# A change to a kernel

A Trainium2 kernel in Tile for eight cores. Each change is traced through the code before it is run; then its result is given, and at the end why.

## The inputs

From the reference program:

~~~python
D_MODEL = 1024
BATCH = 1
SEQ = 1024
DEPTH = 1
HEAD_DIM = 64
D_SSM = D_MODEL
SSM_HEADS = D_SSM // HEAD_DIM
SSM_GROUPS = 4
SSM_STATE = 128
CONV_WIDTH = 4
CHUNK = 128
D_ATT = D_MODEL
ATT_HEADS = D_ATT // HEAD_DIM
Q_BLOCK = 128
D_MIX = D_SSM + D_ATT
D_CONV = D_SSM + 2 * SSM_GROUPS * SSM_STATE
D_IN_PROJ = D_SSM + D_CONV + SSM_HEADS + 3 * D_ATT
D_FF = 4 * D_MODEL
EPS = 1e-5
DT_MIN = 1e-3
DT_MAX = 1e-1
kernel_name = "hybrid_ssd_stickbreaking_trunk"
_first_inputs = setup_float32
_narrow_inputs = setup_float32
~~~

The reference program's inputs, by name, type and shape, before any split over the cores:

~~~text
x: bfloat16 [1, 1024, 1024]
norm_mix_g: bfloat16 [1, 1024]
w_in: bfloat16 [1, 1024, 6160]
conv_w: bfloat16 [1, 4, 2048]
conv_b: bfloat16 [1, 2048]
dt_bias: bfloat16 [1, 16]
a_log: bfloat16 [1, 16]
d_skip: bfloat16 [1, 16]
ssd_norm_g: bfloat16 [1, 1024]
att_norm_g: bfloat16 [1, 1024]
w_out: bfloat16 [1, 2048, 1024]
norm_mlp_g: bfloat16 [1, 1024]
w_up: bfloat16 [1, 1024, 4096]
w_down: bfloat16 [1, 4096, 1024]
final_norm_g: bfloat16 [1024]
~~~

## The kernel

This version passes the check below. Lines that stand in the diff are not repeated here, as marked.

~~~python
import concourse.bass as bass
import concourse.tile as tile
from concourse import mybir
from contextlib import ExitStack
BF = mybir.dt.bfloat16
FH = mybir.dt.float16
F32 = mybir.dt.float32
ACT = mybir.ActivationFunctionType
ALU = mybir.AluOpType
P = 128
EPS = 1e-5
GROUPS = [list(range(8))]
KB = 1024
def input_shard_spec():
    return {}
def kernel(tc: tile.TileContext, ins: dict, outs: list) -> None:
    nc = tc.nc
    PSUM = bass.MemoryType.PSUM
    x_d = ins["x"][0]
    w_in = ins["w_in"][0]
    out_d = outs[0][0]
    psp = nc.sync.partition_id()
    with ExitStack() as st:
        E = st.enter_context
        keep = E(tc.tile_pool(name="keep", bufs=1))
        arena = E(tc.tile_pool(name="arena", bufs=1))
        pmm = E(tc.tile_pool(name="pmm", bufs=2, space=PSUM))
        pbig = E(tc.tile_pool(name="pbig", bufs=2, space=PSUM))
        pacc = E(tc.tile_pool(name="pacc", bufs=1, space=PSUM))
        def mm(dtype=F32):
            return pmm.tile([P, 512], dtype, name="mm", tag="mm")
        def big():
            return pbig.tile([P, 1024], F32, name="big", tag="big")
        def acc():
            return pacc.tile([P, 1024], F32, name="acc", tag="acc")
        def at(name, shape, dtype, off):
            return arena.tile(shape, dtype, name=name, offset=off)
        def kt(name, shape, dtype):
            return keep.tile(shape, dtype, name=name)
        ident = kt("ident", [P, P], BF)
        idh = kt("idh", [P, P], FH)
        ones = kt("ones", [P, P], BF)
        nones = kt("nones", [P, P], FH)
        utri = kt("utri", [P, P], BF)
        slow = kt("slow", [P, P], BF)
        ntri = kt("ntri", [P, P], FH)
        smask = kt("smask", [P, P], FH)
        negm = kt("negm", [P, P], BF)
        mhalf = kt("mhalf", [P, 1], F32)
        cols = kt("cols", [P, 64], F32)
        stat = kt("stat", [P, 64], F32)
        rowc = kt("rowc", [16, P], BF)
        rows = kt("rows", [24, P], BF)
        rfin = kt("rfin", [P, 1], F32)
        rowg = kt("rowg", [8, P], BF)
        xown = kt("xown", [P, 1024], BF)
        gfin = kt("gfin", [P, 1024], BF)
        yrs = kt("yrs", [P, 8, P], BF)
        yra = kt("yra", [P, 8, P], BF)
        dtt = kt("dtt", [P, 8, 2], F32)
        dtb = kt("dtb", [P, 2], BF)
        alog = kt("alog", [P, 2], BF)
        aneg = kt("aneg", [P, 2], F32)
        dskip = kt("dskip", [P, 1], BF)
        aff = kt("aff", [P, 8, 2], F32)
        abf = kt("abf", [P, 8, 2], BF)
        dec = kt("dec", [P, 2, 16], F32)
        wout = at("wout", [P, 16, 1024], BF, 0)
        wup = [at(f"wup{k}", [P, 4096], BF, (32 + 8 * k) * KB) for k in range(5)]
        A0 = 72 * KB
        asend = at("asend", [P, 8, P], BF, A0)
        sp = [at(f"sp{h}", [P, 4608], FH, A0 + 2 * KB + h * 9 * KB) for h in range(2)]
        kTp = at("kTp", [P, 2, 1024], FH, A0 + 20 * KB)
        qT = at("qT", [P, 1024], FH, A0 + 24 * KB)
        vp = at("vp", [P, 8, 256], FH, A0 + 26 * KB)
        amt = [[at(f"am{h}{i}", [P, 1024], FH, A0 + (30 + 4 * h + 2 * i) * KB) for i in range(2)] for h in range(2)]
        nst = [[at(f"ns{h}{i}", [P, 1024], FH, A0 + (38 + 4 * h + 2 * i) * KB) for i in range(2)] for h in range(2)]
        U0 = 118 * KB
        u3 = [at(f"u{n}", [P, 1027], FH, U0 + n * 2112) for n in range(3)]
        junk = at("junk", [P, 1024], BF, U0 + 3 * 2112)
        junkv = at("junkv", [P, 1024], BF, A0)
        R0 = 129536
        hT = at("hT", [P, 8, 1024], FH, R0)
        wq, wk, wx, wb, wc, wz = [at(f"w{i}", [P, 8, P], BF, R0 + 16 * KB + i * 2048) for i in range(6)]
        wv = at("wv", [P, 8, 130], BF, R0 + 28 * KB)
        X0 = R0 + 28 * KB + 2080
        xt = [at(f"xt{i}", [P, 1024], BF, X0 + i * 2048) for i in range(8)]
        hx = [at(f"hx{i}", [P, 1024], FH, X0 + 16 * KB + i * 2048) for i in range(8)]
        def wsl(off, n=P):
            return w_in[:, bass.ds(off, n)].rearrange("(k p) c -> p k c", p=P)
        zT = at("zT", [P, 1024], FH, A0 + 30 * KB)
        nc.vector.memset(rowc[:], 0.0)
        nc.scalar.dma_start(rowg[:], ins["norm_mix_g"].rearrange("o (r c) -> (o r) c", c=P))
        for i in range(8):
            nc.sync.dma_start(xt[i][:], x_d[i * P:(i + 1) * P, :])
        cw = ins["conv_w"][0]
        cb = ins["conv_b"]
        gsel = psp // 2
        nc.sync.dma_start(wx[:], wsl(psp * 128 + 1024))
        nc.sync.dma_start(wv[:, :, 0:128], wsl(psp * 128 + 5136))
        nc.sync.dma_start(wv[:, :, 128:130], wsl(psp * 2 + 3072, 2))
        nc.sync.dma_start(rowc[0:4, :], cw[:, bass.ds(psp * 128, P)])
        nc.sync.dma_start(rowc[12:13, :], cb[:, bass.ds(psp * 128, P)])
# ... lines 104 to 115 stand in the diff
        nc.sync.dma_start(rows[8:16, :], ins["ssd_norm_g"].rearrange("o (r c) -> (o r) c", c=P))
        nc.sync.dma_start(rows[16:24, :], ins["att_norm_g"].rearrange("o (r c) -> (o r) c", c=P))
        for h in range(2):
            nc.sync.dma_start(dskip[h * 64:h * 64 + 64, :],
                              ins["d_skip"][:, bass.ds(psp * 2 + h, 1)].to_broadcast([64, 1]))
        for q in range(4):
            nc.sync.dma_start(wout[:, 4 * q:4 * q + 4, :],
                              ins["w_out"][0, 512 * q:512 * q + 512, :].rearrange("(k p) d -> p k d", p=P))
        for k in range(5):
            nc.sync.dma_start(wup[k][:], ins["w_up"][0, k * P:(k + 1) * P, :])
        nc.sync.dma_start(xown[:], x_d[bass.ds(psp * 128, P), :])
        nc.sync.dma_start(gfin[:], ins["final_norm_g"].rearrange("(o d) -> o d", o=1).to_broadcast([P, 1024]))
        def tri(t, val, pat, cm, op, fill):
# ... lines 129 to 208 stand in the diff
                for k in range(8):
                    nc.tensor.matmul(ps[:, 256 * i:256 * i + 130], hT[:, k, (b + i) * P:(b + i + 1) * P], wv[:, k, :],
                                     start=(k == 0), stop=(k == 7))
            pv = ps[:].rearrange("p (b w) -> p b w", w=256)
            nc.scalar.activation(dtt[:, b:b + 2, :], pv[:, :, 128:130], ACT.Copy)
# ... lines 214 to 238 stand in the diff
        Ed = at("Ed", [P, 8, 2, P], BF, S0 + 8 * KB)
        CBm = at("CBm", [P, 8, P], BF, S0 + 12 * KB)
        Btok = at("Btok", [P, 8, P], BF, S0 + 14 * KB)
        xdtp = at("xdtp", [P, 8, 256], BF, S0 + 16 * KB)
        prevp = at("prevp", [P, 8, 256], BF, S0 + 20 * KB)
# ... lines 244 to 426 stand in the diff
        x1 = at("x1", [P, 1024], F32, T0)
        ysq = at("ysq", [P, 8, P], BF, T0 + 4 * KB)
        xb = at("xb", [P, 1024], BF, T0 + 6 * KB)
        junk2 = at("junk2", [P, 1024], BF, T0 + 8 * KB)
        L0 = A0 + 32 * KB
        h2 = at("h2", [P, 8, P], BF, L0)
# ... lines 433 to 440 stand in the diff
            for r in range(8):
                nc.tensor.matmul(ps[:, 0:1], ysq[:, r, :], ones[:, 0:1], start=(r == 0), stop=(r == 7))
            rr = stat[:, 20 + half:21 + half]
            rms(ps[:, 0:1], rr)
            return rr
        rr = out_rms(yrs, 0)
        for q in range(2):
            ps = mm()
            sl = slice(512 * q, 512 * q + 512)
            for r in range(8):
                nc.tensor.matmul(ps[:], yrs[:, r, :], wout[:, r, sl], start=(r == 0), stop=(r == 7))
            nc.vector.scalar_tensor_tensor(x1[:, sl], ps[:], rr, xown[:, sl], ALU.mult, ALU.add)
        pas = []
        for q in range(2):
            ps = mm()
            sl = slice(512 * q, 512 * q + 512)
            for r in range(8):
                nc.tensor.matmul(ps[:], yra[:, r, :], wout[:, 8 + r, sl], start=(r == 0), stop=(r == 7))
            pas.append(ps)
            if q == 0:
                rr = out_rms(yra, 1)
        for q in range(2):
            sl = slice(512 * q, 512 * q + 512)
            nc.vector.scalar_tensor_tensor(xb[:, sl], pas[q][:], rr, x1[:, sl], ALU.mult, ALU.add)
            tp = pbig.tile([P, 2048], BF, name="bigt", tag="big")
            for b in range(4):
                k = 4 * q + b
                nc.tensor.transpose(tp[:, b * P:(b + 1) * P], xb[:, k * P:(k + 1) * P], ident[:])
            for b in range(4):
                k = 4 * q + b
                if b % 2 == 0:
                    nc.scalar.activation(h2[:, k, :], tp[:, b * P:(b + 1) * P], ACT.Copy, scale=col(24 + k))
                else:
                    nc.vector.tensor_scalar(h2[:, k, :], tp[:, b * P:(b + 1) * P], col(24 + k), None, ALU.mult)
        for q in range(2):
            sl = slice(512 * q, 512 * q + 512)
            nc.vector.scalar_tensor_tensor(x1[:, sl], pas[q][:], rr, x1[:, sl], ALU.mult, ALU.add)
        nc.scalar.activation(junk2[:], x1[:], ACT.Square, accum_out=stat[:, 24:25])
        rms(stat[:, 24:25], stat[:, 25:26])
        r2sq = stat[:, 28:29]
        nc.vector.tensor_tensor(r2sq, stat[:, 25:26], stat[:, 25:26], ALU.mult)
        for g in range(8):
            ps = mm()
            for b in range(4):
                f = 4 * g + b
                for k in range(8):
                    nc.tensor.matmul(ps[:, b * P:(b + 1) * P], wup[k][:, f * P:(f + 1) * P], h2[:, k, :],
                                     start=(k == 0), stop=(k == 7))
            r_ = rl[g % 2]
            nc.scalar.activation(r_[:], ps[:], ACT.Relu)
            nc.vector.tensor_tensor(u[:, 4 * g:4 * g + 4, :].rearrange("p f t -> p (f t)"), r_[:], r_[:], ALU.mult)
        every = at("every", [P, 8, 1024], BF, 32 * KB)
        everyr = at("everyr", [P, 8, 1], F32, 48 * KB)
        res = [at(f"res{i}", [P, 1024], BF, 49 * KB + i * 2 * KB) for i in range(8)]
        pieces = ((0, 512), (512, 896), (896, 1024))
        with tc.collective(replica_groups=GROUPS, shared_outs=[every[:], everyr[:]], sems=4) as cc:
            incs = []
            for i, (a, b) in enumerate(pieces):
                yd = mm()
                for f in range(32):
                    nc.tensor.matmul(yd[:, 0:b - a], u[:, f, :], wdn[f // 4][:, f % 4, a:b],
                                     start=(f == 0), stop=(f == 31))
                nc.vector.scalar_tensor_tensor(x1[:, a:b], yd[:, 0:b - a], r2sq, x1[:, a:b], ALU.mult, ALU.add)
                nc.vector.tensor_tensor(fin[:, a:b], x1[:, a:b], gfin[:, a:b], ALU.mult)
                incs.append(cc.remote_dma_broadcast_einops(every[:, :, a:b], fin[:, a:b], remote_sem=cc.sems[i],
                                                           repeat="R p f -> S p R f"))
                nc.scalar.activation(junk2[:, a:b], x1[:, a:b], ACT.Square, accum_out=stat[:, 30 + i:31 + i])
                if i == 1:
                    nc.vector.tensor_tensor(stat[:, 26:27], stat[:, 30:31], stat[:, 31:32], ALU.add)
            nc.vector.tensor_tensor(stat[:, 26:27], stat[:, 26:27], stat[:, 32:33], ALU.add)
            rms(stat[:, 26:27], rfin[:])
            incs.append(cc.remote_dma_broadcast_einops(everyr[:], rfin[:], remote_sem=cc.sems[3],
                                                       repeat="R p f -> S p R f"))
            for i, (a, b) in enumerate(pieces):
                cc.wait_inc(cc.sems[i], incs[i], acquire=[every[:, :, a:b]])
            cc.wait_inc(cc.sems[3], incs[3], acquire=[everyr[:]])
        for r in range(8):
            nc.vector.tensor_scalar(res[r][:], every[:, r, :], everyr[:, r, :], None, ALU.mult)
            (nc.sync if r % 2 == 0 else nc.scalar).dma_start(out_d[r * P:(r + 1) * P, :], res[r][:])
~~~

## The check

Each version is built for the chip and then run in the instruction-level simulator with its race detector on. The run must end, and the outputs must be finite and agree with the reference within bounds. A version can fail by a data race, a semaphore race, a deadlock, NaN or inf, wrong values, a read of memory that it has not written, or a refusal by the build. The simulator fills memory that was never written with NaN and refuses most reads of bytes that still belong to an earlier tile. Tile gives a tile its slot at its first write; tiles of one tag take their slots in the order in which the code first writes them, while other ready work may be reordered; a deadlock over slots is found when the kernel is built.

## Change 1, to the kernel above

~~~diff
--- before.py
+++ after.py
@@ -104,12 +104,12 @@
         nc.sync.dma_start(dtb[:], ins["dt_bias"][:, bass.ds(psp * 2, 2)].to_broadcast([P, 2]))
         nc.sync.dma_start(rowc[4:8, :], cw[:, bass.ds(gsel * 128 + 1024, P)])
         nc.sync.dma_start(rowc[8:12, :], cw[:, bass.ds(gsel * 128 + 1536, P)])
+        nc.sync.dma_start(wb[:], wsl(gsel * 128 + 2048))
         nc.sync.dma_start(wq[:], wsl(psp * 128 + 3088))
         nc.sync.dma_start(rowc[13:14, :], cb[:, bass.ds(gsel * 128 + 1024, P)])
         nc.sync.dma_start(rowc[14:15, :], cb[:, bass.ds(gsel * 128 + 1536, P)])
         nc.sync.dma_start(alog[:], ins["a_log"][:, bass.ds(psp * 2, 2)].to_broadcast([P, 2]))
         nc.sync.dma_start(wk[:], wsl(psp * 128 + 4112))
-        nc.sync.dma_start(wb[:], wsl(gsel * 128 + 2048))
         nc.sync.dma_start(wc[:], wsl(gsel * 128 + 2560))
         nc.sync.dma_start(wz[:], wsl(psp * 128))
         nc.sync.dma_start(rows[0:8, :], ins["norm_mlp_g"].rearrange("o (r c) -> (o r) c", c=P))
@@ -129,80 +129,62 @@
             nc.vector.memset(t[:], val)
             nc.gpsimd.affine_select(t[:], t[:], pattern=[[pat, P]], compare_op=op, fill=fill,
                                     base=0, channel_multiplier=cm)
-        nc.vector.memset(nones[:], -1.0)
-        tri(ident, 0.0, -1, 1, ALU.not_equal, 1.0)
-        nc.vector.memset(vp[:], 0.0)
-        nc.vector.tensor_copy(idh[:], ident[:])
-        nc.vector.memset(mhalf[:], -0.5)
-        tri(smask, 1.0, 1, -1, ALU.is_gt, 0.0)
-        tri(utri, 1.0, 1, -1, ALU.is_ge, 0.0)
-        tri(slow, 1.0, -1, 1, ALU.is_gt, 0.0)
-        tri(ntri, -1.0, -1, 1, ALU.is_ge, 0.0)
-        tri(negm, 0.0, 1, -1, ALU.is_gt, -1e30)
-        nc.vector.memset(ones[:], 1.0)
-        nc.vector.memset(kTp[0:64, 1, :], 0.0)
-        nc.vector.memset(kTp[64:128, 0, :], 0.0)
-        for u in u3:
-            nc.vector.memset(u[:, 0:3], 0.0)
-        warm = acc()
-        vpf = vp[:].rearrange("p a b -> p (a b)")
-        for i in range(22):
-            nc.tensor.matmul(warm[:, 0:512], nones[:], vpf[:, 0:512], start=True, stop=True)
         def col(i):
             return cols[:, i:i + 1]
         def rms(ss, dst, n=1):
             nc.vector.tensor_scalar(dst, ss, 1.0 / 1024, EPS, ALU.mult, ALU.add)
             nc.gpsimd.tensor_tensor(dst, dst, mhalf[:].to_broadcast([P, n]), ALU.pow)
-        def norm_half(c):
-            for i in range(4 * c, 4 * c + 4):
-                ss = stat[:, i:i + 1]
-                if i not in (1, 3):
-                    nc.scalar.activation(junk[:], xt[i][:], ACT.Square, accum_out=ss)
-                else:
-                    nc.vector.tensor_tensor_reduce(junkv[:], xt[i][:], xt[i][:], 1.0, 0.0, ALU.mult, ALU.add, accum_out=ss)
-                if i % 2 == 1:
-                    rms(stat[:, i - 1:i + 1], stat[:, 7 + i:9 + i], 2)
-                    for m in (i - 1, i):
-                        nc.vector.tensor_scalar(hx[m][:], xt[m][:], stat[:, 8 + m:9 + m], None, ALU.mult)
-        def trans_half(c):
-            tps = [pbig.tile([P, 2048], FH, name="bigh", tag="big") for _ in range(2)]
-            for b in range(4):
-                for k in range(8):
-                    o = (k % 4) * 512 + b * P
-                    nc.tensor.transpose(tps[k // 4][:, o:o + P], hx[4 * c + b][:, k * P:(k + 1) * P], idh[:])
+        def square(i, vector=False):
+            if vector:
+                nc.vector.tensor_tensor_reduce(junkv[:], xt[i][:], xt[i][:], 1.0, 0.0, ALU.mult, ALU.add,
+                                               accum_out=stat[:, i:i + 1])
+            else:
+                nc.scalar.activation(junk[:], xt[i][:], ACT.Square, accum_out=stat[:, i:i + 1])
+        def rstd(i):
+            rms(stat[:, i:i + 2], stat[:, 8 + i:10 + i], 2)
+        def norm(i):
+            nc.vector.tensor_scalar(hx[i][:], xt[i][:], stat[:, 8 + i:9 + i], None, ALU.mult)
+        def trans(tps, i):
+            for k in range(8):
+                o = (k % 4) * 512 + (i % 4) * P
+                nc.tensor.transpose(tps[k // 4][:, o:o + P], hx[i][:, k * P:(k + 1) * P], idh[:])
+        def trans_out(tps, c):
             for k in range(8):
                 src = tps[k // 4][:, (k % 4) * 512:(k % 4 + 1) * 512]
                 dst = hT[:, k, c * 512:(c + 1) * 512]
-                if k % 2 == 0:
+                if k in (1, 3, 5):
+                    nc.scalar.activation(dst, src, ACT.Copy, scale=col(16 + k))
+                else:
                     nc.vector.tensor_scalar(dst, src, col(16 + k), None, ALU.mult)
-                else:
-                    nc.scalar.activation(dst, src, ACT.Copy, scale=col(16 + k))
+        def tbuf():
+            return [pbig.tile([P, 2048], FH, name="bigh", tag="big") for _ in range(2)]
+        def chan_part(ps, w, c, ks):
+            for k in ks:
+                nc.tensor.matmul(ps[:], w[:, k, :], hT[:, k, c * 512:(c + 1) * 512], start=(k == 0), stop=(k == 7))
         def chan(w, c):
             ps = mm()
-            for k in range(8):
-                nc.tensor.matmul(ps[:], w[:, k, :], hT[:, k, c * 512:(c + 1) * 512], start=(k == 0), stop=(k == 7))
+            chan_part(ps, w, c, range(8))
             return ps
+        def u_out(n, c, ps, vector):
+            dst = u3[n][:, 3 + c * 512:3 + (c + 1) * 512]
+            if vector:
+                nc.vector.tensor_copy(dst, ps[:])
+            else:
+                nc.scalar.activation(dst, ps[:], ACT.Copy)
         xsT, BT, CT = [at(n, [P, 1024], FH, X0 + i * 2048) for i, n in enumerate(("xsT", "BT", "CT"))]
         ysend = at("ysend", [P, 8, P], BF, X0 + 6 * KB)
         ctas = [at("cta0", [P, 1024], FH, X0 + 8 * KB), at("cta1", [P, 1024], FH, U0 + 3 * 2112)]
         ctb = at("ctb", [P, 1024], FH, X0 + 10 * KB)
-        def u_half(n, w, c):
-            ps = chan(w, c)
-            dst = u3[n][:, 3 + c * 512:3 + (c + 1) * 512]
-            if n > 0 or c == 1:
-                nc.vector.tensor_copy(dst, ps[:])
-            else:
-                nc.scalar.activation(dst, ps[:], ACT.Copy)
-        def conv(n, d):
-            u, cta = u3[n], ctas[n % 2]
-            nc.vector.tensor_scalar(cta[:], u[:, 3:1027], col(4 * n + 3), col(12 + n), ALU.mult, ALU.add)
-            for i in range(3):
-                nc.vector.tensor_scalar(ctb[:], u[:, i:i + 1024], col(4 * n + i), None, ALU.mult)
-                nc.vector.tensor_tensor(cta[:], cta[:], ctb[:], ALU.add)
-            if n > 0:
-                nc.vector.tensor_copy(d[:, 0:1], sp[1][:, 0:1])
-            nc.scalar.activation(d[:], cta[:], ACT.Tanh)
-            nc.vector.scalar_tensor_tensor(d[:], d[:], 1.0, cta[:], ALU.add, ALU.mult)
+        def conv0(n):
+            nc.vector.tensor_scalar(ctas[n % 2][:], u3[n][:, 3:1027], col(4 * n + 3), col(12 + n), ALU.mult, ALU.add)
+        def conv(n, i):
+            cta = ctas[n % 2]
+            nc.vector.tensor_scalar(ctb[:], u3[n][:, i:i + 1024], col(4 * n + i), None, ALU.mult)
+            nc.vector.tensor_tensor(cta[:], cta[:], ctb[:], ALU.add)
+        def silu_t(n, d):
+            nc.scalar.activation(d[:], ctas[n % 2][:], ACT.Tanh)
+        def silu_m(n, d):
+            nc.vector.scalar_tensor_tensor(d[:], d[:], 1.0, ctas[n % 2][:], ALU.add, ALU.mult)
         def vdt(b):
             ps = mm()
             for i in range(2):
@@ -214,25 +196,97 @@
             for i in range(2):
                 nc.scalar.activation(vp[:, b + i, :].rearrange("p (a w) -> p a w", w=128)[:, :, 0:64],
                                      ps[:, 256 * i:256 * i + 128].rearrange("p (a w) -> p a w", w=64), ACT.Copy)
-        norm_half(0)
+        ET = mybir.EngineType
+        E(tc.manual_schedule(engines={ET.PE, ET.Activation, ET.DVE}))
+        nc.vector.memset(nones[:], -1.0)
+        nc.vector.memset(zT[:, 0:512], 0.0)
+        tri(ident, 0.0, -1, 1, ALU.not_equal, 1.0)
+        nc.vector.memset(mhalf[:], -0.5)
+        tri(smask, 1.0, 1, -1, ALU.is_gt, 0.0)
+        tri(utri, 1.0, 1, -1, ALU.is_ge, 0.0)
+        tri(slow, 1.0, -1, 1, ALU.is_gt, 0.0)
+        tri(ntri, -1.0, -1, 1, ALU.is_ge, 0.0)
+        tri(negm, 0.0, 1, -1, ALU.is_gt, -1e30)
+        nc.vector.memset(ones[:], 1.0)
+        nc.vector.memset(vp[:], 0.0)
+        for u_ in u3:
+            nc.vector.memset(u_[:, 0:3], 0.0)
+        nc.vector.tensor_copy(idh[:], ident[:])
+        warm = acc()
+        def warm_up(n):
+            for _ in range(n):
+                nc.tensor.matmul(warm[:, 0:512], nones[:], zT[:, 0:512], start=True, stop=True)
+        warm_up(6)
         pr = mm(BF)
         nc.tensor.transpose(pr[:, 0:8], rowg[:], ident[0:8, 0:8])
+        warm_up(9)
+        square(0)
+        square(1, True)
         nc.vector.tensor_copy(cols[:, 16:24], pr[:, 0:8])
-        norm_half(1)
-        trans_half(0)
-        u_half(0, wx, 0)
-        trans_half(1)
-        for b in (0, 2):
-            vdt(b)
-        u_half(0, wx, 1)
+        square(2)
+        rstd(0)
+        square(3, True)
+        norm(0)
+        norm(1)
+        rstd(2)
+        tps = tbuf()
+        trans(tps, 0)
+        trans(tps, 1)
+        nc.vector.memset(kTp[0:64, 1, :], 0.0)
+        norm(2)
+        norm(3)
+        trans(tps, 2)
+        trans(tps, 3)
+        square(4)
+        square(5)
+        rstd(4)
+        trans_out(tps, 0)
+        square(6)
+        square(7)
+        ps = chan(wx, 0)
+        u_out(0, 0, ps, False)
+        norm(4)
+        norm(5)
+        rstd(6)
+        nc.vector.memset(kTp[64:128, 0, :], 0.0)
+        vdt(0)
+        tps = tbuf()
+        trans(tps, 4)
+        trans(tps, 5)
+        norm(6)
+        norm(7)
+        vdt(2)
+        ps = chan(wb, 0)
+        u_out(1, 0, ps, False)
+        trans(tps, 6)
+        trans(tps, 7)
+        trans_out(tps, 1)
+        ps = chan(wq, 0)
+        nc.scalar.activation(qT[:, 0:512], ps[:], ACT.Copy, scale=0.125)
+        ps = chan(wx, 1)
+        u_out(0, 1, ps, True)
         pr = mm(BF)
         nc.tensor.transpose(pr[:, 0:16], rowc[:], ident[0:16, 0:16])
         nc.vector.tensor_scalar(cols[:, 0:16], pr[:, 0:16], 0.5, None, ALU.mult)
-        for b in (4, 6):
-            vdt(b)
-        conv(0, xsT)
+        ps = chan(wb, 1)
+        u_out(1, 1, ps, False)
+        conv0(0)
+        for i in range(3):
+            conv(0, i)
+        vdt(4)
+        vdt(6)
+        pr = mm(BF)
+        nc.tensor.transpose(pr[:, 0:24], rows[:], ident[0:24, 0:24])
         nc.vector.tensor_tensor(dtt[:], dtt[:], dtb[:].unsqueeze(1).to_broadcast([P, 8, 2]), ALU.add)
+        nc.vector.tensor_copy(cols[:, 24:48], pr[:, 0:24])
+        nc.scalar.activation(aneg[:], alog[:], ACT.Exp)
+        silu_t(0, xsT)
         nc.scalar.activation(dtt[:], dtt[:], ACT.Softplus)
+        conv0(1)
+        conv(1, 0)
+        silu_m(0, xsT)
+        ps = chan(wq, 1)
+        nc.scalar.activation(qT[:, 512:1024], ps[:], ACT.Copy, scale=0.125)
         S0 = X0 + 12 * KB
         aU = at("aU", [P, 16, P], BF, S0)
         Lw = at("Lw", [P, 8, 2, P], BF, S0 + 4 * KB)
@@ -244,183 +298,241 @@
         xdd = at("xdd", [P, 8, 2, 64], BF, A0)
         nc.gpsimd.memset(xdtp[:], 0.0)
         nc.gpsimd.memset(prevp[:], 0.0)
-        nc.scalar.activation(aneg[:], alog[:], ACT.Exp)
         for h in range(2):
             nc.vector.tensor_scalar(aff[:, :, h], dtt[:, :, h], aneg[:, h:h + 1], -1.0, ALU.mult, ALU.mult)
         aff2 = aff[:].rearrange("p c h -> p (c h)")
         abf2 = abf[:].rearrange("p c h -> p (c h)")
         nc.vector.tensor_copy(abf2, aff2)
         for g in range(16):
-            nc.vector.tensor_scalar(aU[:, g, :], utri[:], aff2[:, g:g + 1], None, ALU.mult)
+            (nc.vector if g < 12 else nc.gpsimd).tensor_scalar(aU[:, g, :], utri[:], aff2[:, g:g + 1], None, ALU.mult)
         aUf = aU[:].rearrange("p g l -> p (g l)")
-        def decay_quarter(q):
+        def decay(q):
             ps = acc()
-            for i, (t, lhs) in enumerate(((Lw, slow), (Ed, ones))):
+            for i, lhs in enumerate((slow, ones)):
                 nc.tensor.matmul(ps[:, 512 * i:512 * i + 512], lhs[:], aUf[:, q * 512:(q + 1) * 512], start=True, stop=True)
             for i, t in enumerate((Lw, Ed)):
                 nc.scalar.activation(t[:].rearrange("p c h l -> p (c h l)")[:, q * 512:(q + 1) * 512],
                                      ps[:, 512 * i:512 * i + 512], ACT.Exp)
-        for c in range(2):
+        def k_out(c, ps):
             sl = slice(c * 512, (c + 1) * 512)
-            ps = chan(wq, c)
-            nc.scalar.activation(qT[:, sl], ps[:], ACT.Copy, scale=0.125)
-            if c == 1:
-                ps = mm()
-                nc.tensor.matmul(ps[:, 0:16], slow[:], abf2, start=True, stop=True)
-                nc.tensor.matmul(ps[:, 16:32], ones[:], abf2, start=True, stop=True)
-                nc.scalar.activation(dec[:].rearrange("p a c -> p (a c)"), ps[:, 0:32], ACT.Exp)
-                decay_quarter(0)
-        for c in range(2):
-            sl = slice(c * 512, (c + 1) * 512)
-            ps = chan(wk, c)
             nc.vector.tensor_copy(kTp[0:64, 0, sl], ps[0:64, :])
             nc.scalar.activation(kTp[64:128, 1, sl], ps[64:128, :], ACT.Copy)
-            decay_quarter(1 + c)
-        decay_quarter(3)
-        pr = mm(BF)
-        nc.tensor.transpose(pr[:, 0:24], rows[:], ident[0:24, 0:24])
-        nc.vector.tensor_copy(cols[:, 24:48], pr[:, 0:24])
+        xdv = xdtp[:].rearrange("p c (h w) -> p c h w", h=2)
+        pvv = prevp[:].rearrange("p c (h w) -> p c h w", h=2)
+        def x_tok(q):
+            tp = mm(FH)
+            for b in range(4):
+                c = 4 * q + b
+                nc.tensor.transpose(tp[:, b * P:(b + 1) * P], xsT[:, c * P:(c + 1) * P], idh[:])
+            nc.vector.tensor_tensor(xdv[:, 4 * q:4 * q + 4, :, 0:64], tp[:].rearrange("p (c h f) -> p c h f", c=4, h=2),
+                                    dtt[:, 4 * q:4 * q + 4, :].unsqueeze(3).to_broadcast([P, 4, 2, 64]), ALU.mult)
+        def b_tok(q):
+            tp = mm(FH)
+            for b in range(4):
+                c = 4 * q + b
+                nc.tensor.transpose(tp[:, b * P:(b + 1) * P], BT[:, c * P:(c + 1) * P], idh[:])
+            nc.vector.tensor_copy(Btok[:, 4 * q:4 * q + 4, :].rearrange("p c n -> p (c n)"), tp[:])
+        ps = chan(wk, 0)
+        k_out(0, ps)
+        ps = mm()
+        nc.tensor.matmul(ps[:, 0:16], slow[:], abf2, start=True, stop=True)
+        nc.tensor.matmul(ps[:, 16:32], ones[:], abf2, start=True, stop=True)
+        nc.scalar.activation(dec[:].rearrange("p a c -> p (a c)"), ps[:, 0:32], ACT.Exp)
+        decay(0)
+        ps = chan(wk, 1)
+        k_out(1, ps)
+        decay(1)
+        conv(1, 1)
+        conv(1, 2)
+        x_tok(0)
+        x_tok(1)
+        decay(2)
+        silu_t(1, BT)
+        nc.vector.tensor_tensor(xdd[:], xdv[:, :, :, 0:64],
+                                dec[:, 0, :].rearrange("p (c h) -> p c h", h=2).unsqueeze(3).to_broadcast([P, 8, 2, 64]),
+                                ALU.mult)
+        ps = mm()
+        chan_part(ps, wc, 0, range(8))
+        u_out(2, 0, ps, True)
+        silu_m(1, BT)
+        decay(3)
         woff = [sum(1024 - 128 * i for i in range(j)) for j in range(9)]
+        order = [(j, h) for j in range(7, -1, -1) for h in range(2)]
         def qk(ps, h, j, stop):
             W = 1024 - 128 * j
             for o in range(0, W, 512):
                 n = min(512, W - o)
                 nc.tensor.matmul(ps[:, o:o + n], kTp[:, h, j * P:(j + 1) * P], qT[:, 128 * j + o:128 * j + o + n],
                                  start=True, stop=stop)
-        for j in range(7, -1, -1):
+        def soft(j, h):
             W = 1024 - 128 * j
+            ps = big()
+            qk(ps, h, j, True)
+            s = sp[h][:, woff[j]:woff[j] + W]
+            nc.scalar.activation(s, ps[:, 0:W], ACT.Softplus)
+            nc.vector.tensor_tensor(s[:, 0:P], s[:, 0:P], smask[:], ALU.mult)
+        szT = at("szT", [P, 1024], FH, U0 + 3 * 2112)
+        prev = at("prev", [P, 8, P], F32, S0)
+        def z_out(c, ps):
+            nc.vector.tensor_copy(zT[:, c * 512:(c + 1) * 512], ps[:])
+        def prev_step(sts, c):
+            o = (c % 4) * P
             for h in range(2):
-                ps = big()
-                qk(ps, h, j, True)
-                s = sp[h][:, woff[j]:woff[j] + W]
-                nc.scalar.activation(s, ps[:, 0:W], ACT.Softplus)
-                nc.vector.tensor_tensor(s[:, 0:P], s[:, 0:P], smask[:], ALU.mult)
-        for n, (w, d) in ((1, (wb, BT)), (2, (wc, CT))):
-            u_half(n, w, 0)
-            u_half(n, w, 1)
-            conv(n, d)
-        szT = at("szT", [P, 1024], FH, U0 + 3 * 2112)
-        nc.vector.tensor_copy(szT[:, 0:1], sp[1][:, 0:1])
-        for c in range(2):
-            ps = chan(wz, c)
-            sl = slice(c * 512, (c + 1) * 512)
-            nc.scalar.activation(zT[:, sl], ps[:], ACT.Copy)
-        nc.scalar.activation(szT[:], zT[:], ACT.Tanh, scale=0.5)
-        nc.vector.scalar_tensor_tensor(szT[:], szT[:], 1.0, zT[:], ALU.add, ALU.mult)
-        for q in range(2):
+                hs = slice(64 * h, 64 * h + 64)
+                nc.vector.scalar_tensor_tensor(prev[:, c + 1, hs], prev[:, c, hs], dec[:, 1, 2 * c + h:2 * c + h + 1],
+                                               sts[c // 4][:, o + 64 * h:o + 64 * h + 64], ALU.mult, ALU.add)
+        soft(7, 0)
+        soft(7, 1)
+        ps = mm()
+        chan_part(ps, wc, 1, range(4))
+        soft(6, 0)
+        soft(6, 1)
+        chan_part(ps, wc, 1, range(4, 8))
+        u_out(2, 1, ps, True)
+        soft(5, 0)
+        soft(5, 1)
+        b_tok(0)
+        b_tok(1)
+        conv0(2)
+        soft(4, 0)
+        soft(4, 1)
+        sts = [mm(), mm()]
+        for c in range(7):
+            o = (c % 4) * P
+            nc.tensor.matmul(sts[c // 4][:, o:o + P], Btok[:, c, :], xdd[:, c, :, :].rearrange("p h f -> p (h f)"),
+                             start=True, stop=True)
+        conv(2, 0)
+        nc.vector.tensor_copy(prev[:, 1, :], sts[0][:, 0:P])
+        soft(3, 0)
+        prev_step(sts, 1)
+        prev_step(sts, 2)
+        soft(3, 1)
+        for c in range(3, 7):
+            prev_step(sts, c)
+        soft(2, 0)
+        ps = mm()
+        chan_part(ps, wz, 0, range(4))
+        conv(2, 1)
+        soft(2, 1)
+        chan_part(ps, wz, 0, range(4, 8))
+        z_out(0, ps)
+        soft(1, 0)
+        conv(2, 2)
+        soft(1, 1)
+        ps = mm()
+        chan_part(ps, wz, 1, range(4))
+        soft(0, 0)
+        soft(0, 1)
+        chan_part(ps, wz, 1, range(4, 8))
+        z_out(1, ps)
+        nc.vector.tensor_copy(pvv[:, 1:8, :, 0:64], prev[:, 1:8, :].rearrange("p c (h f) -> p c h f", h=2))
+        ya = acc()
+        S = [None, None]
+        first = [True, True]
+        def score(j, h):
+            W = 1024 - 128 * j
+            sj = sp[h][:, woff[j]:woff[j] + W]
+            ps = big()
+            qk(ps, h, j, False)
+            for o in range(0, W, 512):
+                n = min(512, W - o)
+                nc.tensor.matmul(ps[:, o:o + n], ntri[:], sj[:, o:o + n], start=False, stop=False)
+            nc.tensor.matmul(ps[:, 0:P], ident[:], negm[:], start=False, stop=(S[h] is None))
+            if S[h] is not None:
+                for o in range(0, W, 512):
+                    a, b = max(o, P), min(W, o + 512)
+                    if b > a:
+                        nc.tensor.matmul(ps[:, a:b], nones[:], S[h][:, a - P:b - P], start=False, stop=True)
+            am = amt[h][j % 2]
+            if j == 0:
+                nc.scalar.activation(am[:, 0:512], ps[:, 0:512], ACT.Exp)
+                nc.scalar.activation(am[:, 512:1024], ps[:, 512:1024], ACT.Exp)
+            else:
+                nc.scalar.activation(am[:, 0:W], ps[:, 0:W], ACT.Exp)
+            if j > 0:
+                ns = nst[h][j % 2]
+                nc.vector.tensor_copy(ns[:, 0:P], sj[:, 0:P])
+                if S[h] is not None:
+                    nc.vector.tensor_tensor(ns[:, P:W], S[h][:, 0:W - P], sj[:, P:W], ALU.add)
+                S[h] = ns
+        def values(j, h):
+            am = amt[h][j % 2]
+            for o in range(0, 1024, 512):
+                a, b = max(o, 128 * j), o + 512
+                if b > a:
+                    bank = o // 512
+                    nc.tensor.matmul(ya[:, a:b], vp[:, j, 64 * h:64 * h + 128], am[:, a - 128 * j:b - 128 * j],
+                                     start=first[bank], stop=(j == 0 and h == 1), skip_group_check=True)
+                    first[bank] = False
+        def cb(q):
             ps = mm()
             for b in range(4):
                 cs = slice((4 * q + b) * P, (4 * q + b + 1) * P)
                 nc.tensor.matmul(ps[:, b * P:(b + 1) * P], BT[:, cs], CT[:, cs], start=True, stop=True)
             nc.vector.tensor_tensor(CBm[:, 4 * q:4 * q + 4, :], ps[:].rearrange("p (c l) -> p c l", c=4),
                                     utri[:].unsqueeze(1).to_broadcast([P, 4, P]), ALU.mult)
-        for h in range(2):
-            nc.vector.tensor_tensor(Lw[:, :, h, :], Lw[:, :, h, :], CBm[:], ALU.mult)
-            nc.vector.tensor_tensor(Ed[:, :, h, :], Ed[:, :, h, :], CT[:].rearrange("p (c l) -> p c l", c=8), ALU.mult)
-        xdv = xdtp[:].rearrange("p c (h w) -> p c h w", h=2)
-        pvv = prevp[:].rearrange("p c (h w) -> p c h w", h=2)
-        for q in range(2):
-            tp = mm(FH)
-            for b in range(4):
-                c = 4 * q + b
-                nc.tensor.transpose(tp[:, b * P:(b + 1) * P], BT[:, c * P:(c + 1) * P], idh[:])
-            nc.vector.tensor_copy(Btok[:, 4 * q:4 * q + 4, :].rearrange("p c n -> p (c n)"), tp[:])
-            tp = mm(FH)
-            for b in range(4):
-                c = 4 * q + b
-                nc.tensor.transpose(tp[:, b * P:(b + 1) * P], xsT[:, c * P:(c + 1) * P], idh[:])
-            nc.vector.tensor_tensor(xdv[:, 4 * q:4 * q + 4, :, 0:64], tp[:].rearrange("p (c h f) -> p c h f", c=4, h=2),
-                                    dtt[:, 4 * q:4 * q + 4, :].unsqueeze(3).to_broadcast([P, 4, 2, 64]), ALU.mult)
-        nc.vector.tensor_tensor(xdd[:], xdv[:, :, :, 0:64],
-                                dec[:, 0, :].rearrange("p (c h) -> p c h", h=2).unsqueeze(3).to_broadcast([P, 8, 2, 64]),
-                                ALU.mult)
-        prev = at("prev", [P, 8, P], F32, S0)
-        sts = [mm(), mm()]
-        for c in range(7):
-            o = (c % 4) * P
-            nc.tensor.matmul(sts[c // 4][:, o:o + P], Btok[:, c, :], xdd[:, c, :, :].rearrange("p h f -> p (h f)"),
-                             start=True, stop=True)
-        nc.vector.tensor_copy(prev[:, 1, :], sts[0][:, 0:P])
-        for c in range(1, 7):
-            o = (c % 4) * P
-            for h in range(2):
-                hs = slice(64 * h, 64 * h + 64)
-                nc.vector.scalar_tensor_tensor(prev[:, c + 1, hs], prev[:, c, hs], dec[:, 1, 2 * c + h:2 * c + h + 1],
-                                               sts[c // 4][:, o + 64 * h:o + 64 * h + 64], ALU.mult, ALU.add)
-        nc.vector.tensor_copy(pvv[:, 1:8, :, 0:64], prev[:, 1:8, :].rearrange("p c (h f) -> p c h f", h=2))
         ytmp = at("ytmp", [P, 1024], F32, S0 + 12 * KB)
-        for q in range(2):
+        def y_out(q):
             yp = mm()
             for b in range(4):
                 c = 4 * q + b
-                o = yp[:, b * P:(b + 1) * P]
                 n = 2 if c == 0 else 4
                 ops = [(xdtp[:, c, 0:128], Lw[:, c, 0, :]), (xdtp[:, c, 64:192], Lw[:, c, 1, :]),
                        (prevp[:, c, 0:128], Ed[:, c, 0, :]), (prevp[:, c, 64:192], Ed[:, c, 1, :])][:n]
                 for i, (a, w) in enumerate(ops):
-                    nc.tensor.matmul(o, a, w, start=(i == 0), stop=(i == n - 1))
+                    nc.tensor.matmul(yp[:, b * P:(b + 1) * P], a, w, start=(i == 0), stop=(i == n - 1))
             sl = slice(512 * q, 512 * q + 512)
             nc.vector.scalar_tensor_tensor(ytmp[:, sl], xsT[:, sl], dskip[:], yp[:], ALU.mult, ALU.add)
-        nc.vector.scalar_tensor_tensor(ysend[:].rearrange("p s f -> p (s f)"), ytmp[:], 0.5, szT[:], ALU.mult, ALU.mult)
+        def ct_tanh():
+            silu_t(2, CT)
+            silu_m(2, CT)
+        def z_tanh():
+            nc.scalar.activation(szT[:], zT[:], ACT.Tanh, scale=0.5)
+            nc.vector.scalar_tensor_tensor(szT[:], szT[:], 1.0, zT[:], ALU.add, ALU.mult)
+        def lw_mul():
+            for h in range(2):
+                nc.vector.tensor_tensor(Lw[:, :, h, :], Lw[:, :, h, :], CBm[:], ALU.mult)
+        def ed_mul():
+            for h in range(2):
+                nc.vector.tensor_tensor(Ed[:, :, h, :], Ed[:, :, h, :], CT[:].rearrange("p (c l) -> p c l", c=8), ALU.mult)
+        def y_send():
+            nc.vector.scalar_tensor_tensor(ysend[:].rearrange("p s f -> p (s f)"), ytmp[:], 0.5, szT[:], ALU.mult, ALU.mult)
         def exchange(dst, src):
             with tc.collective(replica_groups=GROUPS, shared_outs=[dst[:]], sems=1) as cc:
                 (recv,) = cc.sems
                 inc = cc.remote_dma_broadcast_einops(dst[:], src[:], remote_sem=recv, rearrange="R p S f -> S p R f")
                 cc.wait_inc(recv, inc, acquire=[dst[:]])
-        exchange(yrs, ysend)
-        for k in range(5, 8):
-            t = at(f"wup{k}", [P, 4096], BF, X0 + 12 * KB + (k - 5) * 8 * KB)
-            nc.sync.dma_start(t[:], ins["w_up"][0, k * P:(k + 1) * P, :])
-            wup.append(t)
-        wdn = []
-        for q in range(2):
-            t = at(f"wdn{q}", [P, 4, 1024], BF, R0 + 8 * KB * q)
-            nc.sync.dma_start(t[:], ins["w_down"][0, 512 * q:512 * q + 512, :].rearrange("(k p) d -> p k d", p=P))
-            wdn.append(t)
-        ya = acc()
-        S = [None, None]
-        first = [True, True]
-        for j in range(7, -1, -1):
-            W = 1024 - 128 * j
-            for h in range(2):
-                sj = sp[h][:, woff[j]:woff[j] + W]
-                ps = big()
-                qk(ps, h, j, False)
-                for o in range(0, W, 512):
-                    n = min(512, W - o)
-                    nc.tensor.matmul(ps[:, o:o + n], ntri[:], sj[:, o:o + n], start=False, stop=False)
-                nc.tensor.matmul(ps[:, 0:P], ident[:], negm[:], start=False, stop=(S[h] is None))
-                if S[h] is not None:
-                    for o in range(0, W, 512):
-                        a, b = max(o, P), min(W, o + 512)
-                        if b > a:
-                            nc.tensor.matmul(ps[:, a:b], nones[:], S[h][:, a - P:b - P], start=False, stop=True)
-                am = amt[h][j % 2]
-                if j == 0 and h == 1:
-                    nc.scalar.activation(am[:, 0:512], ps[:, 0:512], ACT.Exp)
-                    nc.scalar.activation(am[:, 512:1024], ps[:, 512:1024], ACT.Exp)
-                else:
-                    nc.scalar.activation(am[:, 0:W], ps[:, 0:W], ACT.Exp)
-                for o in range(0, 1024, 512):
-                    a, b = max(o, 128 * j), o + 512
-                    if b > a:
-                        bank = o // 512
-                        nc.tensor.matmul(ya[:, a:b], vp[:, j, 64 * h:64 * h + 128], am[:, a - 128 * j:b - 128 * j],
-                                         start=first[bank], stop=(j == 0 and h == 1), skip_group_check=True)
-                        first[bank] = False
-                if j > 0:
-                    ns = nst[h][j % 2]
-                    nc.vector.tensor_copy(ns[:, 0:P], sj[:, 0:P])
-                    if S[h] is not None:
-                        nc.vector.tensor_tensor(ns[:, P:W], S[h][:, 0:W - P], sj[:, P:W], ALU.add)
-                    S[h] = ns
+        def gains(a, b, eng):
+            for kk in range(a, b):
+                eng.tensor_scalar(wout[:, kk, :], wout[:, kk, :], col(32 + kk), None, ALU.mult)
+        gains(0, 9, nc.gpsimd)
+        extra = {2: ct_tanh, 4: lambda: (cb(0), cb(1)), 5: z_tanh, 6: lw_mul, 7: ed_mul, 8: lambda: (y_out(0), y_out(1)),
+                 9: y_send, 11: lambda: gains(9, 12, nc.vector), 13: lambda: gains(12, 16, nc.vector)}
+        score(7, 0)
+        for n, (j, h) in enumerate(order):
+            if n + 1 < 16:
+                score(*order[n + 1])
+            if n in extra:
+                extra[n]()
+            values(j, h)
+            if n == 9:
+                exchange(yrs, ysend)
+                for k in range(5, 8):
+                    t = at(f"wup{k}", [P, 4096], BF, X0 + 12 * KB + (k - 5) * 8 * KB)
+                    nc.sync.dma_start(t[:], ins["w_up"][0, k * P:(k + 1) * P, :])
+                    wup.append(t)
+                wdn = []
+                for q in range(2):
+                    t = at(f"wdn{q}", [P, 4, 1024], BF, R0 + 8 * KB * q)
+                    nc.sync.dma_start(t[:], ins["w_down"][0, 512 * q:512 * q + 512, :].rearrange("(k p) d -> p k d", p=P))
+                    wdn.append(t)
         asf = asend[:].rearrange("p s f -> p (s f)")
         nc.scalar.activation(asf[:, 0:512], ya[:, 0:512], ACT.Copy)
         nc.vector.tensor_copy(asf[:, 512:1024], ya[:, 512:1024])
         exchange(yra, asend)
         for q in range(2, 8):
             t = at(f"wdn{q}", [P, 4, 1024], BF, R0 + 8 * KB * q if q < 4 else A0 + 8 * KB * (q - 4))
-            nc.vector.tensor_copy(t[:, 0, 0:1], yra[:, 0, 0:1])
+            nc.gpsimd.tensor_copy(t[:, 0, 0:1], yra[:, 0, 0:1])
             nc.sync.dma_start(t[:], ins["w_down"][0, 512 * q:512 * q + 512, :].rearrange("(k p) d -> p k d", p=P))
             wdn.append(t)
         T0 = R0 + 32 * KB
@@ -433,8 +545,6 @@
         fin = at("fin", [P, 1026], BF, L0 + 14 * KB)
         u = at("u", [P, 32, P], BF, L0 + 4 * KB)
         rl = [at(f"rl{i}", [P, 512], BF, L0 + 12 * KB + i * KB) for i in range(2)]
-        for kk in range(16):
-            nc.vector.tensor_scalar(wout[:, kk, :], wout[:, kk, :], col(32 + kk), None, ALU.mult)
         def out_rms(y, half):
             nc.vector.tensor_tensor(ysq[:], y[:], y[:], ALU.mult)
             ps = big()
~~~

### Trace

1. Hunks in order, no judgement.
 - Hunk 1 (104): the `wb` load moves before `wq` on the sync queue.
 - Hunk 2 (129): set-up and helpers are split (`square`, `rstd`, `norm`, `trans`, `trans_out`, `u_out`, `conv0`, `conv`, `silu_t`, `silu_m`).
 - Hunk 3 (196): `manual_schedule` is entered for PE, Activation and DVE. Warm-up matmuls now read `zT[:, 0:512]`, zeroed first, instead of `vp`. The normalise, transpose and projection calls are laid out by hand.
 - Hunk 4 (244): `aU` is split over DVE and GpSimd. `soft`, `prev_step`, `score`, `values` and an `extra` table interleave the SSD work with attention. Tags `mm`, `big` and `acc` are reused, `zT`/`szT` move, `exchange(yrs, ysend)` goes to n = 9, `gains` goes partly to GpSimd, and the `wdn` touch moves to GpSimd.
 - Hunk 5 (433): the old `wout` gain loop is removed.

2. Load order and gains. `wb` still has its own 2 KiB tile and is read only by `chan(wb, c)`. The gains cover 0–8 on GpSimd, 9–11 and 12–15 on DVE, which is all 16, and `col(32 + kk)` comes from `cols[:, 24:48]`, written before. `wout` is SBUF, so GpSimd is a legal engine. The removed loop is fully replaced.

3. PSUM banks: `mm` has 2 slots of 1 bank, `big` has 2 of 2 banks, `acc` has 1 of 2 banks, so 2 + 4 + 2 = 8. Can the fixed order starve a tag?
 - The first `tbuf()` takes both `big` slots; `trans_out(tps, 0)` precedes `trans(tps, 4)`, so both free.
 - `trans_out(tps, 1)` precedes `soft(7, 0)`.
 - `sts = [mm(), mm()]` holds both `mm` slots. Its last reader is `prev_step(sts, 6)`, and the next `mm()` follows after `soft(2, 0)`.
 - `warm`, four `decay` tiles and `ya` share the single `acc` slot; `decay(3)` is finished before `ya` is first written in `values(7, 0)`.
 The PSUM tags do not cycle.

4. Set-up reads. `cols[:, 16:24]` is copied before `trans_out(tps, 0)`. `cols[:, 0:16]` is copied before `conv0(0)`. `idh` is copied from `ident` before the first `trans`. `rstd(0)` follows `square(0)` and `square(1, True)`, and `norm(0)` follows that. `dtt` is complete after `vdt(6)` before the bias add. Each first read has an earlier writer under its own name.

5. Overlaid arena tiles in the X0 region.
 - `xsT`, `BT`, `CT` lie over `xt0` to `xt2`, `ysend` over `xt3`, `ctas[0]` over `xt4` and `ctb` over `xt5`; their `norm` reads come before `conv0(0)`.
 - `aU` covers `xt6` and `xt7`, last read by `norm(6)` and `norm(7)`.
 - `Lw`, `Ed`, `CBm`, `Btok` and `xdtp` cover `hx0` to `hx7`, last read by `trans(tps, 7)`.
 - `prev` covers `aU`, last read in `decay(3)`; it is first written after the `sts` matmuls.
 - `ytmp` covers `CBm` and `Btok`: `lw_mul` is at n = 6 and `y_out` at n = 8.
 - `wup5` to `wup7` come after `y_send` at n = 9.
 In all of these the old tile's last access stands before the new tile's first write.

6. U0 and A0 regions. `junk`, `cta1` and `szT` share U0 + 3·2112. `square(7)` precedes `conv0(1)`, and `silu_m(1, BT)` precedes `z_tanh`, so this is in order. `junkv`, `xdd` and `asend` share A0: `xdd` is last read by the `sts` matmuls and `asend` is written after the loop.

7. `zT`: `zT = at("zT", [P, 1024], FH, A0 + 30 * KB)` covers A0 + 30 KiB to A0 + 32 KiB. `amt[h][i]` is at `A0 + (30 + 4 * h + 2 * i) * KB`, so `amt[0][0]` covers exactly the same 2 KiB. The diff changes neither definition. In the old code `zT` was read into `szT` before the attention loop wrote any `am`. Does the new order keep that?

8. The loop by hand, with `order` = (7,0), (7,1), (6,0), (6,1), (5,0), (5,1), (4,0), ...
 - Before the loop: `score(7, 0)` writes `amt[0][1]`, since 7 % 2 = 1.
 - n = 0: `score(7, 1)` writes `amt[1][1]`, then `values(7, 0)`.
 - n = 1: `score(6, 0)` takes `am = amt[0][0]` and issues `nc.scalar.activation(am[:, 0:W], ps[:, 0:W], ACT.Exp)` with W = 256. This is the first write of `amt[0][0]`.
 - n = 2: `score(6, 1)`, then `ct_tanh`.
 - n = 5: `score(4, 0)` writes `amt[0][0]` again, and only then `z_tanh` runs `nc.scalar.activation(szT[:], zT[:], ACT.Tanh, scale=0.5)`, followed by a DVE `scalar_tensor_tensor` that also reads `zT`.
 - n = 15: `values(0, 1)`, long past.
 So the last reads of `zT` stand four trips after the first write of the tile over the same bytes.

9. Could the read move ahead? Its only data needs are `z_out(0)` and `z_out(1)`, finished before the loop, so a free scheduler could hoist it. But `E(tc.manual_schedule(engines={ET.PE, ET.Activation, ET.DVE}))` was entered, and its name and the hand-laid order say those engines keep code order. Its implementation is not printed. Both the Exp of `score(6, 0)` and the Tanh of `z_tanh` are on Activation, so the Tanh is behind the Exp.

10. The resulting cycle. A tile's release depends on all its accessors, so `zT` is released only after the Tanh and the DVE multiply of n = 5. The Exp of n = 1 is the first write of `amt[0][0]` and needs that release. The Tanh needs the Exp ahead of it in Activation order. Neither can go first. No other tile intervenes: `zT` is one tile from the warm-up memset to `z_tanh`, with no renaming between. Without such slot waiting, the Tanh would find bytes already overwritten by `amt[0][0]`, which is a stale-tile read rather than a pass.

11. Remaining places. The accumulation into `ya`: bank 1 starts at `values(7, 0)`, bank 0 at `values(3, 0)`, each once through `first`. By the Trainium skill's PSUM page, a later matmul without the first flag overwrites where bits are clear and adds where set, so widening column ranges come out right. `nst[h][j % 2]` alternates between two buffers per head, and the previous `S[h]` is read by PE and DVE before that buffer comes round again. No further fault appears.

12. Weighing: the only fault found is the overlap of `zT` and `amt[0][0]`, and it holds on every run because Activation order is fixed. The version is forecast to fail when the build finds that the Exp of `score(6, 0)` waits for a release that sits behind it on its own engine. A refused stale read of `zT` is the second possibility, if the builder handles the overlay differently.

Verdict before the run: it deadlocks (chance of passing: 5 in 100).

### Result

The version deadlocked.

~~~text
concourse.bass_interp.DeadlockException: Deadlock detected!
Tile wup7_985 (needed by I-986, InstDMACopy from kernel.py::522) is waiting for a slot of tag 'offset=188960 bytes=8192 bufs=1 align_bytes=32' of pool 'arena' (bufs=1); live tiles on the bytes of that tag's free slots: prevp_561, xdtp_560.
Tile wup5_981 (needed by I-982, InstDMACopy from kernel.py::522) is waiting for a slot of tag 'offset=172576 bytes=8192 bufs=1 align_bytes=32' of pool 'arena' (bufs=1); live tiles on the bytes of that tag's free slots: Lw_556.
Tile am00_151 (needed by I-834, InstActivation from kernel.py::451) is waiting for a slot of tag 'offset=104448 bytes=2048 bufs=1 align_bytes=32' of pool 'arena' (bufs=1); all of that tag's slots are held by zT_188.
If the tiles on a line above must be live at the same time, raise bufs= for their tag or give some of them another tag.
If tiles on the same bytes must be live at the same time, give one of them other bytes, for example with offset= or a larger ring window.
Core 0, ins I-843, InstActivation from kernel.py::451 deadlocked waiting for instruction I-834, InstActivation from kernel.py::451 to start in instruction I-843
Core 0, ins I-846, InstActivation from kernel.py::185 deadlocked waiting for instruction I-843, InstActivation from kernel.py::451 to start in instruction I-846
Core 0, ins I-847, InstTensorScalarPtr from kernel.py::187 deadlocked waiting for instruction I-846, InstActivation from kernel.py::185 to complete in instruction I-847
Core 0, ins I-848, InstMatmult from kernel.py::464 deadlocked waiting for instruction I-834, InstActivation from kernel.py::451 to complete in instruction I-848
Core 0, ins I-850, InstMatmult from kernel.py::365 deadlocked waiting for instruction I-848, InstMatmult from kernel.py::464 to start in instruction I-850
Core 0, ins I-851, InstMatmult from kernel.py::439 deadlocked waiting for instruction I-850, InstMatmult from kernel.py::365 to start in instruction I-851
[cut]
~~~

## Trying a fix

Steps 8 to 10 found this fault: `am00_151`, needed by I-834, is the Exp of `score(6, 0)`; its 2048 bytes at 104448, A0 + 30 KiB, are held by `zT_188`. The `wup5` and `wup7` lines follow from it. The table must run `z_tanh` before that Exp.

~~~diff
--- before.py
+++ after.py
@@ -507,5 +507,5 @@
                 eng.tensor_scalar(wout[:, kk, :], wout[:, kk, :], col(32 + kk), None, ALU.mult)
         gains(0, 9, nc.gpsimd)
-        extra = {2: ct_tanh, 4: lambda: (cb(0), cb(1)), 5: z_tanh, 6: lw_mul, 7: ed_mul, 8: lambda: (y_out(0), y_out(1)),
+        extra = {0: z_tanh, 2: ct_tanh, 4: lambda: (cb(0), cb(1)), 6: lw_mul, 7: ed_mul, 8: lambda: (y_out(0), y_out(1)),
                  9: y_send, 11: lambda: gains(9, 12, nc.vector), 13: lambda: gains(12, 16, nc.vector)}
         score(7, 0)
~~~

At n = 0 the Tanh and the DVE multiply follow `score(7, 1)` and precede `score(6, 0)`, so `zT` is released first. Both `z_out` calls are already done, and `szT` takes bytes whose `cta1` was last read by `silu_m(1, BT)`. No tile or byte is added. The waits of `wup5` and `wup7` should end with `y_out`. The remaining risk is a second fault in the collectives or tail, behind the deadlock; a pass is likely. Chance of passing: 85 in 100.

The patched version passed the check.

The run confirms that with `z_tanh` at n = 0 the build orders every instruction and the outputs agree; the patched version was not run on a chip. The patch cures the fault for the check and gives up only the place of one Tanh and one multiply at n = 5. "The table must run `z_tanh`" is too strong: calling it just before the loop, or giving `zT` free bytes, would also break the cycle.

## Why change 1 failed

The rule comes from the slot wait in the message: the first write of a tile placed by offset waits for the last use of the earlier tile on its bytes. That last use must not itself wait for the write, whether behind it on an engine held to code order or through other instructions.

In the earlier kernel the same overlay was safe because both reads of `zT` preceded the attention loop.

On a chip. The build stops while the instructions are being ordered, so no program exists and nothing reaches a chip.

The trace in hindsight. Steps 7 to 10 decided it, and they hold.

Step 9 rested on what `manual_schedule` does, which is not printed. The message bears out its reading, since I-843 waits for I-834 to start and I-846 for I-843.

The second possibility in step 12, a refused stale read of `zT`, did not come about: the builder waits for the slot. The trace named no second fault, and the pass of the patched version showed none.

To carry over. When a change fixes engine order by hand and interleaves formerly separate phases, list every pair of tiles that share arena bytes and check that the old tile's last use does not wait for the new tile's first write. Where both are on one engine held to code order, the last use must stand first. Where they are on different engines, follow the waits between them.
